# A change to a kernel

A Trainium2 kernel in Tile. Each change is traced through the code before it is run; then its result is given, and at the end why.

## The inputs

From the reference program:

~~~python
D_MODEL = 1024
BATCH = 1
SEQ = 256
DEPTH = 2
GRID_W = 64
CTX_LEN = 256
HEAD_DIM = 64
ROPE_THETA = 10000.0
EPS = 1e-6
N_SUB = 3
N_MOD = 3 * N_SUB
D_FF = 2816
S5_WIDTH = D_MODEL // 2
S5_GROUP = 16
S5_GROUPS = S5_WIDTH // S5_GROUP
S5_STATE = 64
S5_MIN_STEP = 1e-3
S5_MAX_STEP = 1e-1
GA_HEADS = (D_MODEL // 2) // HEAD_DIM
GA_KV = GA_HEADS // 4
AB_IN = S5_WIDTH + (GA_HEADS + 2 * GA_KV) * HEAD_DIM
Q_BLOCK = 128
WIN_HEADS = D_MODEL // HEAD_DIM
WIN_KV = WIN_HEADS // 4
WINDOW = 128
WIN_BLOCK = 128
WIN_IN = (WIN_HEADS + 2 * WIN_KV) * HEAD_DIM
N_EVEN = (DEPTH + 1) // 2
N_ODD = DEPTH // 2
kernel_name = 'hybrid_s5_gqa_swa_macaron_dit'
_drawn_inputs = setup_inputs
def setup_inputs(seed: int = 0) -> dict:
    key = jax.random.key(seed)
    ks = iter(jax.random.split(key, 32))
    f32 = jnp.float32
    def nrm(shape, scale):
        return scale * jax.random.normal(next(ks), shape, f32)
    d = D_MODEL
    g, p, hh = S5_GROUPS, S5_STATE, S5_GROUP
    return {
        'x': nrm((BATCH, SEQ, d), 1.0),
        'c': nrm((BATCH, d), 1.0),
        'ctx': nrm((BATCH, CTX_LEN, d), 1.0),
        'c_ctx': nrm((d,), 1.0),
        'mod_w': nrm((DEPTH, d, N_MOD * d), 0.5 * d ** -0.5),
        'mod_b': nrm((DEPTH, N_MOD * d), 0.01),
        'norm_g': 1.0 + nrm((DEPTH, N_SUB, d), 0.02),
        'ffn_wg': nrm((DEPTH, 2, d, D_FF), d ** -0.5),
        'ffn_wu': nrm((DEPTH, 2, d, D_FF), d ** -0.5),
        'ffn_wd': nrm((DEPTH, 2, D_FF, d), D_FF ** -0.5),
        'w_out': nrm((DEPTH, d, d), d ** -0.5),
        'qk_norm': 1.0 + nrm((DEPTH, 2, HEAD_DIM), 0.02),
        'ab_w_in': nrm((N_EVEN, d, AB_IN), d ** -0.5),
        's5_lam_re': -0.5 + nrm((N_EVEN, 2, g, p), 0.01),
        's5_lam_im': jnp.pi * jnp.arange(p, dtype=f32) + nrm((N_EVEN, 2, g, p), 0.01),
        's5_b_re': nrm((N_EVEN, 2, g, p, hh), (2 * hh) ** -0.5),
        's5_b_im': nrm((N_EVEN, 2, g, p, hh), (2 * hh) ** -0.5),
        's5_c_re': nrm((N_EVEN, 2, g, hh, p), p ** -0.5),
        's5_c_im': nrm((N_EVEN, 2, g, hh, p), p ** -0.5),
        's5_log_step': jax.random.uniform(next(ks), (N_EVEN, 2, g), f32,
                                          math.log(S5_MIN_STEP), math.log(S5_MAX_STEP)),
        's5_d': nrm((N_EVEN, S5_WIDTH), 1.0),
        's5_glu_w': nrm((N_EVEN, 2, S5_WIDTH, S5_WIDTH), S5_WIDTH ** -0.5),
        'win_w_in': nrm((N_ODD, d, WIN_IN), d ** -0.5),
        'win_sink': nrm((N_ODD, WIN_HEADS), 0.5),
    }
def setup_inputs(seed=0):
    import zlib
    import numpy as np
    out = dict(_drawn_inputs(seed))
    spreads = {}
    factors = {'mod_b': 5.682,
     'norm_g': 8.0,
     'qk_norm': 8.0,
     's5_lam_re': 64.0,
     's5_lam_im': 37.736,
     's5_b_re': 51.808,
     's5_b_im': 53.976,
     's5_c_re': 53.112,
     's5_c_im': 55.536,
     's5_log_step': 42.336,
     'win_sink': 8.0}
    for name, (base, spread) in spreads.items():
        noise = np.random.default_rng([zlib.crc32(name.encode()), seed]).standard_normal(out[name].shape)
        drawn = base * np.exp(spread * noise) if base else spread * noise
        out[name] = jnp.asarray(drawn.astype(out[name].dtype))
    for name, factor in factors.items():
        out[name] = (out[name] * factor).astype(out[name].dtype)
    return out
~~~

## The kernel

This version passes the check below. Parts that the changes do not touch are left out, as marked.

~~~python
import math
from contextlib import ExitStack
import numpy as np
import concourse.bass as bass
import concourse.tile as tile
from concourse import mybir
from concourse._compat import with_exitstack
from concourse.masks import make_identity
F32 = mybir.dt.float32
F32R = mybir.dt.float32r
BF16 = mybir.dt.bfloat16
AF = mybir.ActivationFunctionType
# ... lines 13 to 17 left out
KT = D // 128
# ... lines 19 to 22 left out
CTX, LAT = 0, 1
SPAN = [slice(0, 256), slice(256, 512)]
NEG = -1e30
def raw_ap(t, offset, pattern):
    return bass.AP(tensor=t.tensor, offset=t.offset + offset, ap=[list(p) for p in pattern])
@with_exitstack
def hybrid_kernel(ctx: ExitStack, tc: tile.TileContext, x, c, ctx_in, c_ctx, mod_w, mod_b, norm_g, ffn_wg, ffn_wu,
# ... lines 30 to 32 left out
    V, S, G, T = nc.vector, nc.scalar, nc.gpsimd, nc.tensor
    dbg = dbg or {}
    def pool(name, bufs=1, **kw):
        return ctx.enter_context(tc.tile_pool(name=name, bufs=bufs, **kw))
# ... lines 37 to 43 left out
    LOG = (6,)
    LOG = [(("wkv", 1), ("wq", 0, 0), ("wq", 0, 1), ("wq", 1, 0), ("wq", 1, 1), ("wo1", 0), ("wo1", 1))[i] for i in LOG]
    DM = (5,)
    MB = 1
    AE = (1, 1)
    TN = 1
# ... lines 50 to 56 stand in the diff
    TLS = (3, 3)
    SF = (1, 1)
    SO = 1
    MA = 2
    MW = 2
# ... lines 62 to 68 stand in the diff
    WX = 1
    WS = 2
    PG = 1
    ST = (1, 1)
    WK0 = 7
    RM = {(0,2):1,(1,0):1,(2,0):1,(2,2):1,(3,2):1,(4,0):1}
    FL = (1, 3)
    SPL = (1, 1, 1, 1)
    LT = 0
    GT = 3
# ... lines 79 to 85 stand in the diff
    const = pool("const")
# ... lines 87 to 92 stand in the diff
    def ps(name, tag="mm", shape=(128, 512)):
# ... lines 94 to 99 stand in the diff
    V.memset(ones, 1.0)
    mhalf = const.tile([128, 1], F32, name="mhalf")
    V.memset(mhalf, -0.5)
    small = {}
# ... lines 104 to 119 left out
    for s_ in range(2):
# ... lines 121 to 126 left out
    def small_cols():
# ... lines 128 to 130 left out
        S.activation(silc[:, :, 0:2], colsA[:, 0:16].rearrange("p (s k) -> p k s", s=2), AF.Silu)
# ... lines 132 to 137 left out
    class Operand:
        def __init__(self, name):
            self.name, self.t = name, [None, None]
            for half in range(2):
                self.renew(half)
        def renew(self, half, dtype=F32R):
            n = "%s%d" % (self.name, half)
            self.t[half] = hpool.tile([128, 2, 4, 256], dtype, name=n, tag=n)
            return self.t[half]
        def __getitem__(self, ix):
            return self.t[ix[2] // 4][ix[:2] + (ix[2] % 4,) + ix[3:]]
    hh, hl = Operand("hh"), Operand("hl")
    def both(p):
        return p.rearrange("p (a b) -> p a b", a=2)
    def tokens(t):
        return t // 2, slice((t % 2) * 128, (t % 2 + 1) * 128)
    bg = []
    lo_q = []
    def tick(hold=False):
        for _ in range(1):
            if not hold:
                flush()
            for _ in range(lo_rate[0]):
                if lo_q:
                    lo_q.pop(0)[1]()
            for g in list(bg):
                if next(g, "end") == "end":
                    bg.remove(g)
    lo_rate = [2]
# ... lines 167 to 175 left out
            n += 1
        if g in bg:
            bg.remove(g)
    def split(dst_hi, dst_lo, src, eng=None):
# ... lines 180 to 185 stand in the diff
    def fetch():
        while st["fetched"] < len(plan) and st["fetched"] < st["released"] + RB:
            i = st["fetched"]
            kind, key, a, b, srcs = plan[i]
            raw = ring.tile([128, 2048], F32, name="raw", tag="raw", bufs=RB)
            rv = raw[:, 0:a * b].rearrange("p (a b) -> p a b", a=a)
            for dst, src in srcs(rv):
                nc.sync.dma_start(dst, src)
            raws[i] = rv
            st["fetched"] += 1
    def prep(upto):
        while st["prepped"] <= upto and st["prepped"] < st["fetched"]:
            i = st["prepped"]
            kind, key, a, b, srcs = plan[i]
# ... lines 200 to 220 stand in the diff
        while lo_q and lo_q[0][0] <= i:
            lo_q.pop(0)[1]()
    def run_mods(n=None):
        while st["cur"] < len(plan) and plan[st["cur"]][0] == "m" and n != 0:
            n = None if n is None else n - 1
            i = st["cur"]
            fetch()
            mod_chunk(plan[i][1], raws.pop(i))
            st["cur"] += 1
            st["released"] += 1
            fetch()
    def ahead():
        i = st["cur"]
        while i < len(plan) and plan[i][0] != "w":
            i += 1
        prep(i)
    def use_raw(key):
        fetch()
        i = next(i for i in raws if plan[i][1] == key)
        return raws.pop(i)
    def done_raw():
        st["released"] += 1
        fetch()
    def use(key, pre=True, mods=True):
        if mods:
            run_mods()
        while plan[st["cur"]][0] == "s":
            st["cur"] += 1
        i = st["cur"]
        assert plan[i][1] == key, (plan[i][1], key)
        fetch()
        prep(i)
        lo_done(i)
        st["cur"] += 1
        if pre:
            ahead()
        return prepped.pop(i)
    def w_spec(key, w, r0, nr, c0, ncol):
        plan.append(("w", key, nr, ncol, lambda rv: [
# ... lines 260 to 266 left out
    def spread(specs, mods):
# ... lines 268 to 270 left out
        for i, sp in enumerate(specs):
# ... lines 272 to 349 left out
    def mod_gen(l, js, alloc, width):
# ... lines 351 to 353 left out
        raw, ma = {}, {}
# ... lines 355 to 362 left out
        for i, (j, c0, k) in enumerate(items):
            load(i + ahead_)
            for s_ in streams[j]:
# ... lines 366 to 370 left out
                else:
                    V.scalar_tensor_tensor(ma[c0, s_], raw[i], silc[:, k, s_:s_ + 1], ma[c0, s_], op0=OP.mult, op1=OP.add)
            raw.pop(i)
            if k == KT - 1 and c0 == n - 1:
# ... lines 375 to 377 left out
                for s_ in streams[j]:
                    for g in range(4):
                        c1, o = divmod(g * 256, width)
                        T.matmul(pm[32 * g:32 * g + 32, 0:256], one2[:, s_], ma[c1, s_][:, o:o + 256],
                                 start=s_ == streams[j][0], stop=s_ == LAT, tile_position=(0, 32 * g))
# ... lines 383 to 386 left out
    def sq_part(d, s_):
        late = sq_late.setdefault(s_, [])
        if d == 0:
            acc[s_] = tt("acc%d" % s_, [128, 256], bufs=1)
            S.activation(acc[s_], xT[:, d, SPAN[s_]], AF.Square)
            return
        if len(late) == NLATE[s_]:
            G.tensor_add(acc[s_], acc[s_], late.pop(0))
        sq = tt("sq", [128, 256], tag="half", bufs=3)
        S.activation(sq, xT[:, d, SPAN[s_]], AF.Square)
        late.append(sq)
    def norm_gen(l, s, s_, wait=NW, lag=1):
# ... lines 399 to 402 left out
        for t in range(2):
            for i, a in enumerate(parts):
# ... lines 405 to 408 left out
        G.tensor_tensor(rr, rs, mhalf.to_broadcast([128, 2]), op=OP.pow)
# ... lines 410 to 415 left out
        for i in range(KT + lag):
            if i < KT:
                assert (l, 3 * s, i) in mod_done and (l, 3 * s + 1, i) in mod_done
                h[i] = tt("h", [128, 256], tag="hh2", bufs=3)
                V.scalar_tensor_tensor(h[i], xT[:, i, sl], m[:, l, 3 * s + 1, i, s_:s_ + 1], pn[:, 0:256],
                                       op0=OP.mult, op1=OP.mult)
                if lag == 0:
                    yield
            k = i - lag
            if k >= 0:
                b = m[:, l, 3 * s, k, s_:s_ + 1]
                S.activation(hh[:, s_, k], h[k], AF.Identity, bias=b)
                if k % 2 == 0 or lag == 0:
                    V.scalar_tensor_tensor(hl[:, s_, k], h[k], b, hh[:, s_, k].bitcast(F32), op0=OP.add, op1=OP.subtract)
                else:
                    G.tensor_add(h[k], h[k], b.to_broadcast([128, 256]))
                    G.tensor_sub(hl[:, s_, k], h[k], hh[:, s_, k].bitcast(F32))
                yield k
    class Norm:
        def __init__(self, l, s, streams=(CTX, LAT), wait=NW, lag=1):
            self.k = {s_: -1 for s_ in streams}
            self.g = {s_: self.run(l, s, s_, (wait[0] + (len(streams) == 2 and wait[0] > 0 and s_ == LAT), wait[1]), lag)
                      for s_ in streams}
        def run(self, l, s, s_, wait, lag):
            for k in norm_gen(l, s, s_, wait, lag):
# ... lines 441 to 449 stand in the diff
            while self.k[s_] < k:
                next(self.g[s_])
            if k == KT - 1 and self.g[s_] in bg:
                bg.remove(self.g[s_])
        def need_both(self, k):
            for s_ in (CTX, LAT):
                next(self.g[s_])
            for s_ in (CTX, LAT):
                self.need(s_, k)
    def residual(d, psrc, l, j, s_):
        if (l, j, d) not in mod_done:
            flush()
        assert (l, j, d) in mod_done
        sl = SPAN[s_]
        V.scalar_tensor_tensor(xT[:, d, sl], psrc, m[:, l, j, d, s_:s_ + 1], xT[:, d, sl], op0=OP.mult, op1=OP.add)
    def hidden_post(hid, pg, pu, w):
        sg = tt("sg", [128, 512], tag="full", bufs=3)[:, 0:w]
        S.activation(sg, pg, AF.Silu)
# ... lines 468 to 475 left out
    def ffn(l, i, nm, hid, nxt, whole=False):
        mj = 2 if i == 0 else 8
        halves = (None,) if whole else (CTX, LAT)
        for f0, n in FG:
            hidden = []
            for fp in range(f0 // 2, (f0 + n) // 2):
                pss = [ps("pu") for _ in range(4)]
                fsl = [slice(0, 128), slice(128, 256)]
                if fp == 0:
                    if whole:
                        if not SO:
                            run_mods(1)
                        for e in ST:
                            lo_q.pop(0)[1]((V, G)[e])
                        flush()
                        nm.need_both(0)
                        ahead()
                        nm.need_both(1)
                        lo_done(st["cur"])
# ... lines 495 to 498 left out
                    for k, z in steps if whole else ():
                        for s_ in (CTX, LAT):
                            nm.need(s_, k)
# ... lines 502 to 518 left out
                    for hi_ in () if whole else halves:
                        for zs in ((0, 1), (2, 3)):
                            if cu is None and zs[0] == 2:
                                cu = use(("u", l, i, fp), pre=False)
                            for k in range(KT):
                                nm.need(hi_, k)
                                for z in zs:
                                    w = cg if z < 2 else cu
                                    mm3(pss[z][:, SPAN[hi_]], (w[0][:, k, fsl[z % 2]], w[1][:, k, fsl[z % 2]]),
                                        (hh[:, hi_, k], hl[:, hi_, k]), k == 0, k == KT - 1)
                                if hi_ == CTX and zs[0] == 0 and k in FK:
# ... lines 530 to 532 left out
                            if hi_ == 1 and zs[0] == 0:
                                ahead()
                    if not whole:
                        rests = [hidden_post(hid, pss[z], pss[2 + z], 512) for z in range(2)]
                else:
                    rests = []
                    for half, key in enumerate("gu"):
                        w = use((key, l, i, fp))
                        for f in range(2):
                            z = half * 2 + f
                            for k in range(KT):
                                mm3(both(pss[z]), (w[0][:, k, fsl[f]], w[1][:, k, fsl[f]]), (hh[:, :, k], hl[:, :, k]),
# ... lines 545 to 553 left out
            if f0 < 18:
                for dp in range(4):
                    cd = use(("d", l, i, f0, dp))
                    pds = [ps("pd") for _ in range(2)]
                    def part(e, f):
                        es = slice(e * 128, (e + 1) * 128)
                        mm3(pds[e], (cd[0][:, f, es], cd[1][:, f, es]), hidden[f], f == 0, f == n - 1)
                    for e in range(2):
                        for f in range(n - 1 if dp == 0 else n):
                            part(e, f)
                        if dp and e == 0:
                            for s_ in (CTX, LAT):
# ... lines 566 to 571 left out
                    for e in range(2) if dp == 0 else (1,):
                        for s_ in (CTX, LAT):
                            residual(dp * 2 + e, pds[e][:, SPAN[s_]], l, mj, s_)
                    calm_tick()
            else:
# ... lines 577 to 582 stand in the diff
                def part(s_, d, fs):
                    cd = cds[d // 4]
                    es = slice((d % 4) * 128, (d % 4 + 1) * 128)
                    if (s_, d) not in pds:
                        pds[s_, d] = ps("pd")
                    for f in fs:
                        mm3(pds[s_, d][:, 0:256], (cd[0][:, f, es], cd[1][:, f, es]),
                            (hidden[f][0][:, SPAN[s_]], hidden[f][1][:, SPAN[s_]]), f == 0, f == n - 1)
                for d in range(LD):
                    part(CTX, d, range(n - 1))
                for o, (s_, d) in enumerate(order):
# ... lines 594 to 604 stand in the diff
                return nx
    def ffn_last(l, i, nm, hid, gB, xo):
        NP = DFF // 256
        accs = []
        def down(fp, hd):
# ... lines 610 to 612 left out
            order = [(f, t, slice(hf * 512, hf * 512 + 512)) for f in range(2) for t in range(2) for hf in range(2)]
            if fp == NP - 1:
                order = [(f, t, hs) for t in range(2) for hs in (slice(0, 512), slice(512, 1024)) for f in range(2)]
            for f, t, hs in order:
                tl = slice(t * 128, (t + 1) * 128)
# ... lines 618 to 626 left out
        for fp in range(NP):
# ... lines 628 to 630 left out
            fsl = [slice(0, 128), slice(128, 256)]
            if fp == 0:
                for half, key in enumerate("gu"):
                    w = use((key, l, i, fp))
                    for k in range(KT):
                        nm.need(LAT, k)
                        for f in range(2):
                            mm3(pu[f][:, half], (w[0][:, k, fsl[f]], w[1][:, k, fsl[f]]),
                                (hh[:, LAT, k], hl[:, LAT, k]), k == 0, k == KT - 1)
# ... lines 640 to 645 left out
            else:
                for half, key in enumerate("gu"):
                    w = use((key, l, i, fp))
                    for f in range(2):
                        for k in range(KT):
                            mm3(pu[f][:, half], (w[0][:, k, fsl[f]], w[1][:, k, fsl[f]]),
                                (hh[:, LAT, k], hl[:, LAT, k]), k == 0, k == KT - 1)
# ... lines 653 to 665 left out
    def attn_loads():
        nc.gpsimd.dma_start(gains, raw_ap(qk_norm, 0, [[0, 128], [1, 256]]).rearrange("p (l z d) -> p l z d", l=2, z=2))
        nc.gpsimd.dma_start(sinkb[:, 0], raw_ap(win_sink, 0, [[0, 128], [1, 16]]))
        nc.gpsimd.dma_start(rp, rope.rearrange("(t p) z -> p t z", p=128))
    def rope_tables(l):
        for z in range(2):
            for hf in range(2):
                hs = slice(hf * 32, hf * 32 + 32)
                ho = slice(32 - hf * 32, 64 - hf * 32)
# ... lines 675 to 677 left out
    masks = const.tile([128, 3, 128], BF16, name="masks")
    sinkb = const.tile([128, 2, 16], F32, name="sinkb")
    def win_masks():
# ... lines 681 to 686 left out
        G.tensor_copy(masks[:, 0:2], mf)
        G.tensor_copy(masks[:, 2], ident)
        G.tensor_scalar(sinkb[:, 1], sinkb[:, 0], -1.0, None, op0=OP.mult)
    scr = const.tile([128, 1], F32, name="scr")
    def warm(f):
        S.activation(scr, ones, f)
    def rope_from(psrc, nh, l, z, t, eng=V):
# ... lines 694 to 697 left out
        for h in range(nh):
            S.activation(sq[:, h * 64:(h + 1) * 64], pv[:, h], AF.Square, accum_out=ss[:, h:h + 1])
        y = tt("hy", [128, 512], tag="h", bufs=2)[:, 0:w].rearrange("p (h d) -> p h d", d=64)
        if t is None:
            V.tensor_mul(y, pv, gains[:, l, z, None, :].to_broadcast([128, nh, 64]))
        else:
            t2 = tt("ht2", [128, 512], tag="full", bufs=3)[:, 0:w].rearrange("p (h d) -> p h d", d=64)
            for hf in range(2):
                hs = slice(hf * 32, hf * 32 + 32)
                ho = slice(32 - hf * 32, 64 - hf * 32)
                V.tensor_mul(t2[:, :, hs], pv[:, :, ho], ropeS[:, z, None, t, hs].to_broadcast([128, nh, 32]))
            V.tensor_mul(y, pv, ropeC[:, z, None, t, :].to_broadcast([128, nh, 64]))
            eng.tensor_add(y, y, t2)
        return y, ss[:, 0:nh]
    ready = set()
    def q_gen(ap, psrc, l, t, qT, h0, tok, rq, lag=1, eng=V, wait=1, ce=V):
        y, ss = rope_from(psrc, 8, l, 0, t, eng)
        for _ in range(wait):
            yield
        G.tensor_scalar(ss, ss, 64.0 / HD, 64.0 * EPS, op0=OP.mult, op1=OP.add)
        G.tensor_tensor(rq[:, 0], ss, mhalf.to_broadcast([128, 8]), op=OP.pow)
# ... lines 719 to 725 stand in the diff
            yield
        for i0 in (0, 4):
            pt = ps("pqt", "tp")
            for i in range(4):
                T.transpose(pt[:, i * 128:(i + 1) * 128],
                            hls[i0 // 4][:, i].rearrange("p a d -> p (a d)").bitcast(F32), ident)
            S.copy(qT[:, h0 + i0:h0 + i0 + 4, tok], pt.rearrange("p (h q) -> p h q", h=4))
        ready.add(("q", l, h0, tok.start))
    def k_gen(ap, psrc, nh, l, t, kTh, kTl, tok, lag=(1, 1)):
        y, ss = rope_from(psrc, nh, l, 1, t)
        G.tensor_scalar(ss, ss, 1.0 / HD, EPS, op0=OP.mult, op1=OP.add)
        r = tt("hr", [128, nh])
        G.tensor_tensor(r, ss, mhalf.to_broadcast([128, nh]), op=OP.pow)
        for _ in range(lag[0]):
            yield
# ... lines 741 to 747 stand in the diff
            hls.append(hl)
        for _ in range(lag[1]):
            yield
        for i0 in range(0, nh, 2):
            pt = ps("pkt", "tp")
            for i in range(2):
                for z in range(2):
                    T.transpose(pt[:, (z * 2 + i) * 128:(z * 2 + i + 1) * 128],
                                hls[i0 // 2][:, i, 2 * z:2 * z + 2].rearrange("p a d -> p (a d)").bitcast(F32), ident)
# ... lines 757 to 763 stand in the diff
        def scores(u, kvl):
            qcol, kvp, hg0, nkb, msk = units[u]
            nk = nkb * 128
            kv = kvp * 2 + kvl
            l = 0 if sinkb is None else 1
            assert ("q", l, (kv * 4 + hg0) // 8 * 8, qcol.start) in ready
            assert all(("k", l, b * 128) in ready for b in range(nkb))
            scs = []
            mx = tt("mx", [128, 8], bufs=3)
            for i in range(2):
                h = kv * 4 + hg0 + i
                sc = ps("sc")
                T.matmul(sc[:, 0:nk], qT[:, h, qcol], kTh[:, kv, 0:nk], start=True, stop=False)
                if msk is not None:
                    T.matmul(sc[:, msk[1] * 128:(msk[1] + 1) * 128], mask[:, 2], mask[:, msk[0]], start=False, stop=False)
                T.matmul(sc[:, 0:nk], qT[:, h, qcol], kTl[:, kv, 0:nk], start=False, stop=True)
# ... lines 780 to 782 left out
        def softmax(u, kvl, prev):
            if (u, kvl) in state:
                qcol, kvp, hg0, nkb, msk = units[u]
                nk = nkb * 128
                scs, mx, _ = state[u, kvl]
                hs = slice((kvp * 2 + kvl) * 4 + hg0, (kvp * 2 + kvl) * 4 + hg0 + 2)
                rqu = rq[:, qcol.start // 128]
                V.tensor_mul(mx[:, 2:4], mx[:, 0:2], rqu[:, 1, hs])
                if sinkb is not None:
                    V.tensor_tensor(mx[:, 2:4], mx[:, 2:4], sinkb[:, 1, hs], op=OP.min)
                    G.tensor_add(mx[:, 4:6], mx[:, 2:4], sinkb[:, 0, hs])
# ... lines 794 to 800 stand in the diff
                    P.append(p)
                if sinkb is not None:
                    S.activation(sm[:, 2:4], mx[:, 4:6], AF.Exp)
                state[u, kvl] = [P, sm]
            if prev in state:
                P, sm = state[prev]
                nk = units[prev[0]][3] * 128
                if sinkb is not None:
                    V.tensor_add(sm[:, 0:2], sm[:, 0:2], sm[:, 2:4])
                V.reciprocal(sm[:, 4:6], sm[:, 0:2])
                for i in range(2):
                    if sinkb is None and i == 0:
                        S.activation(P[i][:, 0:nk], P[i][:, 0:nk], AF.Copy, scale=sm[:, 4:5])
                        continue
                    (G if i else V).tensor_scalar(P[i][:, 0:nk], P[i][:, 0:nk], sm[:, 4 + i:5 + i], None, op0=OP.mult)
        def transposes(u, kvl):
            P, sm = state[u, kvl]
            nkb = units[u][3]
            pts = pt_slots[pt_n[0] % len(pt_slots)]
            pt_n[0] += 1
            for i in range(2):
                pt = ps("ppt", "tp")
                for kb in range(nkb):
                    T.transpose(pt[:, kb * 128:(kb + 1) * 128], P[i][:, kb * 128:(kb + 1) * 128], ident)
                S.copy(pts[:, 0:nkb, i * 128:(i + 1) * 128], pt[:, 0:nkb * 128].rearrange("p (b q) -> p b q", b=nkb))
            state[u, kvl] = pts
        def values(u):
            qcol, kvp, hg0, nkb, msk = units[u]
# ... lines 829 to 834 left out
            for i in range(2):
                hi, lo = dst(u, i)
                V.tensor_copy(hi, po[:, i * 128:(i + 1) * 128])
                V.tensor_sub(lo, po[:, i * 128:(i + 1) * 128], hi.bitcast(F32))
        n = len(subs)
        l = 0 if sinkb is None else 1
        TL, dp, sf = TLS[l], DP[l], SF[l]
        for s_ in range(n + TL):
# ... lines 843 to 857 left out
    tab_d = dram.tile([2, 128, 2, 1024], F32, name="tab_d")
    tp_d = dram.tile([240, 512], F32, name="tp_d")
    u_d = dram.tile([512, 512], F32, name="u_d")
    def me_ap(blk, z):
# ... lines 862 to 869 stand in the diff
            t2, e2 = t if t2 is None else t2, e2 or e
            e.tensor_mul(orr, ar, br)
            e.tensor_mul(t, ai, bi)
            e.tensor_sub(orr, orr, t)
# ... lines 874 to 878 left out
        def out_dma(dst, src):
            late.append((dst, src))
# ... lines 881 to 883 left out
        rowsP = pt_("rowsP", [32, 3, 128], tag="ats", bufs=2)
        rowsS = pt_("rowsS", [64, 3, 128], tag="Et0")
        lsP = pt_("lsP", [32, 2])
        lsS = pt_("lsS", [64, 1])
        for i, src in enumerate((lam_re, lam_im)):
            dma(rowsP[:, i, :], src[0].rearrange("r (q a) p -> (r q) (a p)", a=2))
            for z in range(2):
                dma(rowsS[:, i, 64 * z:64 * z + 64], src[0].rearrange("r g p -> (r g) p"))
# ... lines 892 to 910 left out
        lam = pt_("lam", [128, 3, 96], tag="ks1")
# ... lines 912 to 916 left out
        s0 = pt_("s0", [128, 5, 96], tag="CT0")
        s1 = pt_("s1", [128, 5, 96], tag="CT1")
# ... lines 919 to 922 left out
        G.tensor_tensor(er, ee.to_broadcast(W), xr, op=OP.pow)
# ... lines 924 to 951 left out
        S.activation(sh, th, AF.Sin, scale=0.5)
# ... lines 953 to 955 left out
        V.tensor_scalar(cs, sh, 1.0, None, op0=OP.add)
# ... lines 957 to 1000 left out
        for i in range(5):
            if i % 2:
                yield
            nxt = [pt_("us%d%d" % (i, z), U32) for z in range(2)]
# ... lines 1005 to 1046 left out
        st = slice(32, 96)
# ... lines 1048 to 1059 left out
        for r in range(2):
# ... lines 1061 to 1084 left out
            for blk in range(8 + LAG):
# ... lines 1086 to 1108 left out
                if blk >= LAG:
# ... lines 1110 to 1116 left out
                    ats = pt_("ats", [128, 512], bufs=2)
# ... lines 1118 to 1215 left out
    def mixer_ab(nm, ap, nxt):
# ... lines 1217 to 1220 left out
        for s_ in (CTX, LAT):
# ... lines 1222 to 1263 left out
        def s5t(name, bufs=1):
# ... lines 1265 to 1313 left out
                s5["py"][qd] = ps("py", "ms")
# ... lines 1315 to 1339 left out
        def gelu(qp, jh):
# ... lines 1341 to 1348 left out
            hi, lo = (z.t[0][:, jh, 2 * qp:2 * qp + 2] for z in (hh, hl))
# ... lines 1350 to 1373 left out
        for ch, t in enumerate(MX):
            at_tick(t, mod_raw, ch)
        at_tick(AH, ahead)
# ... lines 1377 to 1390 left out
        kTh = ap.tile([128, 2, 512], F32R, name="kTh")
        kTl = ap.tile([128, 2, 512], F32R, name="kTl")
        v = ap.tile([128, 4, 128], F32, name="v")
        qT = ap.tile([128, 8, 512], F32R, name="qT", tag="big")
        ckv = use(("abkv",))
        for t in range(4):
            tk = slice(t * 128, (t + 1) * 128)
            pkv = ps("pkv")
            for k in range(KT):
                s_, tl = tokens(t)
                mm3(pkv[:, 0:256], (hh[:, s_, k, tl], hl[:, s_, k, tl]), (ckv[0][:, k], ckv[1][:, k]), k == 0, k == KT - 1)
            S.copy(v[:, t], pkv[:, 128:256])
            bg.append(k_gen(ap, pkv[:, 0:128], 2, 0, t - 2 if t >= 2 else None, kTh, kTl, tk))
# ... lines 1404 to 1408 left out
        rq = ap.tile([128, 4, 2, 8], F32, name="rq")
        cqs = {}
        for t in range(4):
            s_, tl = tokens(t)
            pq = ps("pq")
            for i in range(2):
# ... lines 1415 to 1417 left out
                for k in range(4):
                    kk = i * 4 + k
                    mm3(pq, (hh[:, s_, kk, tl], hl[:, s_, kk, tl]), (cq[0][:, k], cq[1][:, k]), kk == 0, kk == KT - 1)
                if i:
                    bg.insert(bg.index(sg_), q_gen(ap, pq, 0, t - 2 if t >= 2 else None, qT, 0, slice(t * 128, (t + 1) * 128), rq[:, t], QL[t]))
                tick()
        tick()
# ... lines 1425 to 1431 stand in the diff
        def wo(pd, cw, c0, k, s_, first, last):
            mm3(both(pd) if s_ is None else pd, [w[:, k % 4, c0:c0 + 128] for w in cw],
                [cat(z, slice(None) if s_ is None else s_, k) for z in range(2)], first, last)
        wA = use(("wo0", 1, 0))
# ... lines 1436 to 1442 left out
        for c2 in range(2):
            pz = [ps("pz", "tp" if z < 2 else "ms") for z in range(4)]
            for z in range(2):
                if c2 and z == 1:
                    ahead()
                for k in range(4):
                    if c2 and z and k == 2:
                        lo_done(len(plan))
                    for e in range(2):
                        fs = slice((c2 * 2 + e) * 128, (c2 * 2 + e + 1) * 128)
                        mm3(both(pz[e * 2 + z]), (cw[z][0][:, k, fs], cw[z][1][:, k, fs]), (hh[:, :, k], hl[:, :, k]),
                            k == 0, k == 3)
                tick()
            for e in range(2):
                ct = c2 * 2 + e
                sg = tt("sgm", [128, 512], tag="full", bufs=3)
                S.activation(sg, pz[e * 2 + 1], AF.Sigmoid)
# ... lines 1460 to 1466 left out
        for ks in ((0, 1), (2, 3)):
            for d in range(4):
                for k in ks:
                    wo(pds[d], wB, d * 128, k, None, False, k == 3)
                if ks[0]:
                    for s_ in (CTX, LAT):
                        residual(d, pds[d][:, SPAN[s_]], 0, 5, s_)
                        sq_part(d, s_)
                tick()
        wA = use(("wo0", 1, 1), pre=False)
        wB = use(("wo0", 0, 1), pre=False)
        def finish(d, pd, s_):
            residual(d, pd, 0, 5, s_)
            sq_part(d, s_)
            tick()
        for s_ in (CTX, LAT):
            pl = []
            for d in range(4, KT):
                pl.append(ps("pwo")[:, 0:256])
                for k in range(4, 8):
                    wo(pl[-1], wA, (d - 4) * 128, k, s_, k == 4, False)
                tick()
            if s_ == LAT:
                ahead()
            for d in range(4, KT):
# ... lines 1492 to 1499 stand in the diff
        w = win_w_in[0]
        for i in range(2):
            w_spec(("wkv", i), w, 512 * i, 4, 1024, 512)
        for hf in range(2):
            for i in range(2):
                w_spec(("wq", hf, i), w, 512 * i, 4, hf * 512, 512)
        for dp in range(4):
            def srcs(rv, cs_=slice(dp * 256, (dp + 1) * 256)):
# ... lines 1508 to 1515 left out
    def mixer_win(nm, ap, nxt):
        kTh = ap.tile([128, 4, 512], F32R, name="kTh1")
        kTl = ap.tile([128, 4, 512], F32R, name="kTl1")
        v = ap.tile([128, 4, 256], F32, name="v1")
        qT = ap.tile([128, 16, 256], F32R, name="qT1")
        rq = ap.tile([128, 2, 2, 16], F32, name="rq1")
        ckv = [use(("wkv", 0), pre=MW == 0 or WA == 0)]
        pk = [ps("pkv1") for _ in range(4)]
        for s_ in (CTX, LAT):
            for kk in range(KT):
                nm.need(s_, kk)
                if kk == 4 and s_ == CTX:
                    ckv.append(use(("wkv", 1), pre=False))
                for t in (0, 1) if s_ == CTX else (2, 3):
                    tl = tokens(t)[1]
                    mm3(pk[t], (hh[:, s_, kk, tl], hl[:, s_, kk, tl]), (ckv[kk // 4][0][:, kk % 4], ckv[kk // 4][1][:, kk % 4]),
                        kk == 0, kk == KT - 1)
                if s_ == CTX and kk in WK:
                    run_mods(1)
                if s_ == CTX and kk == WA:
                    ahead()
                if s_ == LAT and kk == 3:
                    ahead()
                tick()
            for t in (0, 1) if s_ == CTX else (2, 3):
                S.copy(v[:, t], pk[t][:, 256:512])
                bg.append(k_gen(ap, pk[t][:, 0:256], 4, 1, t - 2 if t >= 2 else None, kTh, kTl,
                                slice(t * 128, (t + 1) * 128), KL[s_]))
        for hf in range(2):
            pq = [ps("pq1") for _ in range(2)]
            for i in range(2):
                cq = use(("wq", hf, i))
                for t in range(2):
                    tl = tokens(t)[1]
                    for k in range(4):
                        kk = i * 4 + k
                        mm3(pq[t], (hh[:, LAT, kk, tl], hl[:, LAT, kk, tl]), (cq[0][:, k], cq[1][:, k]), kk == 0, kk == KT - 1)
                    if i == 1:
                        bg.append(q_gen(ap, pq[t], 1, t, qT, hf * 8, slice(t * 128, (t + 1) * 128),
                                        rq[:, t, :, hf * 8:hf * 8 + 8], KL[2 + hf][t],
                                        (V, G)[QE[hf * 2 + t]], SPL[hf * 2 + t],
                                        (V, None)[QC[hf * 2 + t]]))
                    if not (LT and hf and i and t):
                        tick()
        if WX:
            warm(AF.Exp)
        units = [(slice(qt * 128, (qt + 1) * 128), kvp, hg0, 4, (0, 3) if qt == 0 else (1, 2))
# ... lines 1563 to 1569 stand in the diff
            for e in range(2):
                d = dp * 2 + e
                pd = ps("pwo1")
                for k in range(KT):
                    mm3(pd[:, 0:256], (cw[0][:, k, fsl[e]], cw[1][:, k, fsl[e]]), (hh[:, LAT, k], hl[:, LAT, k]), k == 0, k == KT - 1)
                residual(d, pd[:, 0:256], 1, 5, LAT)
                sq_part(d, LAT)
# ... lines 1577 to 1585 left out
        nm = nxt()
        xo_part(0)
        next(nm.g[LAT])
        prep(st["cur"] + 1)
        xo_part(1)
        nm.need(LAT, KT - 1)
# ... lines 1592 to 1605 left out
    for l, i, j in ((0, 1, 8), (1, 0, None)):
        for n, sp in enumerate(ffn_specs(l, i)):
# ... lines 1608 to 1621 left out
        xnat.append(ring.tile([128, 2048], F32, name="xnat", tag="whi" if t < 2 else "wlo", bufs=2))
# ... lines 1623 to 1626 left out
    for s_ in (CTX, LAT):
# ... lines 1628 to 1644 left out
    with tc.tile_pool(name="hid", bufs=1) as hid, tc.tile_pool(name="prep", bufs=1) as pp:
        nm = Norm(0, 0, wait=(0, 1), lag=0)
# ... lines 1647 to 1655 left out
        def nxt():
# ... lines 1657 to 1663 left out
    with tc.tile_pool(name="mix0", bufs=1) as ap:
        nm = mixer_ab(nm, ap, Norm(0, 2))
    dump("x1")
    with tc.tile_pool(name="hid2", bufs=1) as hid:
        def nxt(s_, tables=None):
# ... lines 1669 to 1676 left out
    with tc.tile_pool(name="mix1", bufs=1) as ap:
        nm, pxs = mixer_win(nm, ap, lambda: Norm(1, 2, (LAT,), wait=(0, 1)))
    dump("x4")
    with tc.tile_pool(name="hid3", bufs=1) as hid:
# ... lines 1681 to 1716 left out
    for i, (shape, dtype) in enumerate(_OUTS):
# ... lines 1718 to 1722 left out
~~~

## The check

Each version is built for the chip and then run in the instruction-level simulator with its race detector on. The run must end, and the outputs must be finite and agree with the reference within bounds. A version can fail by a data race, a semaphore race, a deadlock, NaN or inf, wrong values, a read of memory that it has not written, or a refusal by the build. The simulator fills memory that was never written with NaN and refuses most reads of bytes that still belong to an earlier tile. Tile gives a tile its slot at its first write; tiles of one tag take their slots in the order in which the code first writes them, while other ready work may be reordered; a deadlock over slots is found when the kernel is built.

## Change 1, to the kernel above

~~~diff
--- before.py
+++ after.py
@@ -50,7 +50,7 @@
     TG = 0
     ML = 1
     CN = 1
-    NLATE = (1, 2)
+    NLATE = (1, 3)
     WU = 0
     MX = ()
     DP = (0, 0)
@@ -62,7 +62,7 @@
     AB1 = 6
     WA = 2
     IL = 0
-    NW = (1, 1)
+    NW = (0, 2)
     LD = 3
     KC = 0
     QC = (0, 1, 0, 0)
@@ -79,7 +79,6 @@
     GN = 1
     AH = 26
     KL = ((3, 7), (1, 2), (2, 3), (1, 1))
-    PB = (8, 6)
     TBB = 3
     SB = 1
     ctx.enter_context(tc.manual_schedule())
@@ -87,6 +86,7 @@
     resid = pool("resid")
     hpool = pool("hpool")
     ring = pool("ring")
+    xw = pool("xw")
     tmp = pool("tmp")
     psum = pool("psum", space=PSUM)
     dram = pool("dram", space=DRAM)
@@ -94,6 +94,11 @@
         return psum.tile(list(shape), F32, name=name, tag=tag, bufs={"mm": 4, "tp": 2, "ms": 2}[tag])
     def tt(name, shape, tag=None, bufs=2, dtype=F32):
         return tmp.tile(list(shape), dtype, name=name, tag=tag or name, bufs=bufs)
+    xn = [0]
+    def xt_(name, shape, dtype=F32, i=None):
+        if i is None:
+            i = xn[0] = (xn[0] + 1) % 8
+        return xw.tile(list(shape), dtype, name=name, tag="x%d" % i)
     ident = const.tile([128, 128], F32, name="ident")
     make_identity(nc, ident)
     ones = const.tile([128, 1], F32, name="ones")
@@ -180,6 +185,7 @@
         (S.copy if eng is None else eng.tensor_copy)(dst_hi, src)
         V.tensor_sub(dst_lo, src, dst_hi.bitcast(F32))
     RB = 3
+    FIRST = (("abu", 0), ("g", 0, 1, 0), ("g", 1, 0, 0), ("wkv", 0), ("g", 1, 1, 0))
     plan = []
     st = {"cur": 0, "fetched": 0, "released": 0, "prepped": 0}
     raws, prepped = {}, {}
@@ -200,21 +206,35 @@
             if kind != "w":
                 st["prepped"] += 1
                 continue
-            hi = ring.tile([128, 2048], F32R, name="whi", tag="whi", bufs=2)
-            lo = ring.tile([128, 2048], F32R, name="wlo", tag="wlo", bufs=2)
             n = a * b
             raw = raws.pop(i)
-            v = [t[:, 0:n].rearrange("p (a b) -> p a b", a=a) for t in (hi, lo)]
-            np_ = 4 if lo_rate[0] == 1 else 2
-            for j in range(np_):
-                js = slice(j * a // np_, (j + 1) * a // np_)
-                S.copy(v[0][:, js], raw[:, js])
-                lo_q.append((i, lambda eng=G if key in LOG else V, js=js, v=v, raw=raw, a=a: lo_part(js, v, raw, a, eng)))
+            if key in FIRST:
+                assert n == 2048
+                np_ = 4
+                v = [Pieces(z, a, b) for z in ("fhi", "flo")]
+                pieces = list(zip(v[0].t, v[1].t))
+            else:
+                hi = ring.tile([128, 2048], F32R, name="whi", tag="whi", bufs=2)
+                lo = ring.tile([128, 2048], F32R, name="wlo", tag="wlo", bufs=2)
+                v = [t[:, 0:n].rearrange("p (a b) -> p a b", a=a) for t in (hi, lo)]
+                np_ = 4 if lo_rate[0] == 1 else 2
+                pieces = [[t[:, j * a // np_:(j + 1) * a // np_] for t in v] for j in range(np_)]
+            for j, (ph, pl_) in enumerate(pieces):
+                src = raw[:, j * a // np_:(j + 1) * a // np_]
+                S.copy(ph, src)
+                lo_q.append((i, lambda eng=G if key in LOG else V, ph=ph, pl_=pl_, src=src, last=j == np_ - 1:
+                             lo_part(ph, pl_, src, last, eng)))
             prepped[i] = v
             st["prepped"] += 1
-    def lo_part(js, v, raw, a, eng):
-        eng.tensor_sub(v[1][:, js], raw[:, js], v[0][:, js].bitcast(F32))
-        if js.stop == a:
+    class Pieces:
+        def __init__(self, name, a, b):
+            self.n = a // 4
+            self.t = [xt_(name, [128, a // 4, b], F32R, 2 * j + (name == "flo")) for j in range(4)]
+        def __getitem__(self, ix):
+            return self.t[ix[1] // self.n][(ix[0], ix[1] % self.n) + ix[2:]]
+    def lo_part(ph, pl_, src, last, eng):
+        eng.tensor_sub(pl_, src, ph.bitcast(F32))
+        if last:
             st["released"] += 1
             fetch()
     def lo_done(i):
@@ -441,9 +461,6 @@
                 if k is not None:
                     self.k[s_] = k
                 yield
-        def push(self, s_):
-            if 0 <= self.k[s_] < KT - 1:
-                self.need(s_, self.k[s_] + 1)
         def start(self, s_):
             bg.append(self.g[s_])
         def need(self, s_, k):
@@ -577,6 +594,7 @@
                 cds = [use(("d", l, i, f0, dp), pre=dp == 0) for dp in range(2)]
                 nx = nxt()
                 lo_rate[0] = 1
+                ahead()
                 order = [(s_, d) for hf in range(2) for s_ in (CTX, LAT) for d in range(4 * hf, 4 * hf + 4)] if IL else \
                     [(s_, d) for s_ in (CTX, LAT) for d in range(KT)]
                 pds = {}
@@ -594,11 +612,9 @@
                     part(s_, d, (n - 1,) if o < LD else range(n))
                     residual(d, pds.pop((s_, d))[:, 0:256], l, mj, s_)
                     sq_part(d, s_)
-                    if s_ == LAT and d == 3:
-                        ahead()
+                    if s_ == LAT and d == 5:
+                        prep(st["cur"] + 1)
                     tick()
-                    if s_ == LAT:
-                        nx.push(CTX)
                     if d == KT - 1:
                         nx.start(s_)
                 lo_rate[0] = 2
@@ -719,7 +735,7 @@
         G.tensor_scalar(rq[:, 1], rq[:, 0], -1.0, None, op0=OP.mult)
         hls = []
         for i0 in (0, 4):
-            hl = ap.tile([128, 4, 2, 64], F32R, name="qhl", tag="qhl", bufs=2 if l == 0 else 4)
+            hl = ap.tile([128, 4, 2, 64], F32R, name="qhl", tag="qhl", bufs=2) if l == 0 else xt_("qhl", [128, 4, 2, 64], F32R)
             split(hl[:, :, 0], hl[:, :, 1], y[:, i0:i0 + 4], ce)
             hls.append(hl)
         for _ in range(lag):
@@ -741,7 +757,7 @@
         V.tensor_mul(y, y, r[:, :, None].to_broadcast([128, nh, 64]))
         hls = []
         for i0 in range(0, nh, 2):
-            hl = ap.tile([128, 2, 4, 64], F32R, name="khl", tag="P", bufs=PB[l])
+            hl = xt_("khl", [128, 2, 4, 64], F32R)
             yy = y[:, i0:i0 + 2, None, :].to_broadcast([128, 2, 2, 64])
             (S.copy if KC & 1 + l else V.tensor_copy)(hl[:, :, 0:2], yy)
             V.tensor_sub(hl[:, :, 2:4], yy, hl[:, :, 0:2].bitcast(F32))
@@ -757,7 +773,7 @@
             S.copy(kTh[:, i0:i0 + 2, tok], pt[:, 0:256].rearrange("p (h q) -> p h q", h=2))
             S.copy(kTl[:, i0:i0 + 2, tok], pt[:, 256:512].rearrange("p (h q) -> p h q", h=2))
         ready.add(("k", l, tok.start))
-    def attention(ap, units, qT, rq, kTh, kTl, v, dst, pt_slots, mask=None, sinkb=None, pbufs=4):
+    def attention(ap, units, qT, rq, kTh, kTl, v, dst, pt_slots, mask=None, sinkb=None):
         subs = [(u, kvl) for u in range(len(units)) for kvl in range(2)]
         state = {}
         pt_n = [0]
@@ -794,7 +810,7 @@
                 sm = tt("smx", [128, 8], bufs=3)
                 P = []
                 for i in range(2):
-                    p = ap.tile([128, 512], F32, name="P", tag="P", bufs=pbufs)
+                    p = xt_("P", [128, 512])
                     S.activation(p[:, 0:nk], scs[i][:, 0:nk], AF.Exp, bias=mx[:, 2 + i:3 + i],
                                  scale=rqu[:, 0, hs.start + i:hs.start + i + 1],
                                  accum_out=sm[:, i:i + 1])
@@ -862,8 +878,16 @@
         return me_d[blk // 2][:, blk % 2].rearrange("p e b z n -> p (e b) z n")[:, :, z, :]
     rho8 = const.tile([128, 32], F32, name="rho8")
     def s5_prep(pp):
+        xi = {"CT0": 0, "CT1": 1, "ks0": 2, "ks1": 3, "Et0": 4, "Et1": 5}
+        na = [0]
         def pt_(name, shape, tag=None, bufs=1):
-            return pp.tile(list(shape), F32, name=name, tag=tag or name, bufs=bufs)
+            tag = tag or name
+            if tag == "ats":
+                na[0] += 1
+                return xt_(name, shape, F32, 6 + na[0] % 2)
+            if tag in xi:
+                return xt_(name, shape, F32, xi[tag])
+            return pp.tile(list(shape), F32, name=name, tag=tag, bufs=bufs)
         E = G
         def cmul(orr, oi, ar, ai, br, bi, t, e=None, t2=None, e2=None):
             e = e or E
@@ -1425,7 +1449,7 @@
         units = [(slice(qt * 128, (qt + 1) * 128), 0, hg0, 4 if qt >= 2 else 2, None) for qt in range(4) for hg0 in (0, 2)]
         attention(ap, units, qT, rq, kTh, kTl, v,
                   lambda u, i: tuple(z[:, u // 4, 4 + units[u][2] + i, tokens(u // 2)[1]] for z in (hh, hl)),
-                  [z[:, s_] for z in (hh.renew(0, F32), hl.renew(0, F32)) for s_ in (CTX, LAT)], pbufs=PB[0])
+                  [z[:, s_] for z in (hh.renew(0, F32), hl.renew(0, F32)) for s_ in (CTX, LAT)])
         gc = ap.tile([128, 2, 2, 4, 256], F32R, name="gc", tag="big")
         def cat(z, s_, k):
             return (hh, hl)[z][:, s_, k] if k >= 4 else gc[:, z, s_, k]
@@ -1492,8 +1516,6 @@
                 for k in range(4):
                     wo(pl[d - 4], wB, (d - 4) * 128, k, s_, False, k == 3)
                 finish(d, pl[d - 4], s_)
-                if s_ == LAT:
-                    nxt.push(CTX)
             nxt.start(s_)
         return nxt
     def win_specs():
@@ -1563,7 +1585,7 @@
                  for kvp in range(2) for qt in range(2) for hg0 in (0, 2)]
         attention(ap, units, qT, rq, kTh, kTl, v,
                   lambda u, i: tuple(z[:, LAT, units[u][1] * 4 + units[u][2] + i, units[u][0]] for z in (hh, hl)),
-                  [ap.tile([128, 4, 256], F32, name="pts%d" % i) for i in range(4)], mask=masks, sinkb=sinkb, pbufs=PB[1])
+                  [ap.tile([128, 4, 256], F32, name="pts%d" % i) for i in range(4)], mask=masks, sinkb=sinkb)
         fsl = [slice(0, 128), slice(128, 256)]
         for dp in range(4):
             cw = use(("wo1", dp))
~~~

### Trace

1. Hunks in order.
 - `NLATE` (1,2)→(1,3): number of live `sq` tiles (tag "half", 3 buffers).
 - `NW` (1,1)→(0,2): the norm generators' default waits.
 - `PB` is deleted and pool `xw` added, with `xt_` giving tags x0..x7, one slot each, round robin or by index.
 - `FIRST`, `Pieces`, `prep`, `lo_part`: five first weights go to eight x tiles instead of whi/wlo.
 - `push` and its two calls are removed. The ffn tail calls `ahead()` early and `prep(st["cur"] + 1)` at LAT d 5.
 - `qhl` (l=1), `khl` and `P` move to x tags. `pbufs` is dropped.
 - `s5_prep` tags CT0..Et1 go to x0..x5, and "ats" to x6/x7.

2. Names and shapes. A piece is [128, a/4, b] with a*b = 2048, so 512 words or 2048 bytes. P is [128,512], qhl 4·2·64 = 512 words, and khl 2·4·64 = 512 words. Printed s5 shapes are no larger: s0 has 480 words, lam 288, ats 512. Every printed read of `PB` and `pbufs` is removed, as are both printed `push` calls. `Norm` reads `NW` after its assignment. Closed.

3. Indexing of `Pieces`. `w[0][:, k, fsl[f]]` gives ix = (slice, k, slice). With a=8, n=2: k=0 → tile 0 row 0, k=3 → tile 1 row 1, k=7 → tile 3 row 1. For wkv a=4, n=1, and `ckv[0][0][:, kk % 4]` gives (slice, 3) → tile 3 row 0. Hi tags are x0,x2,x4,x6 and lo tags x1,x3,x5,x7, all distinct. Each `S.copy(ph, src)` is emitted before its `lo_part`, and `use` runs `lo_done(i)` before returning. The abu reads are left out. The `ST` call passes the engine positionally, and `eng` is still the lambda's first parameter. F32R outputs on S and V match the old form.

4. `released` accounting. The last of four pieces has `last=j == np_ - 1`, so each raw is released once, after its fourth subtraction is issued. Early binding of ph, pl_, src and last in the lambda is correct. Closed.

5. Ring slots in the ffn tail. `cds` occupies both whi slots. Does the early `ahead()` need a third? The next first weights ("abu",0), ("g",1,0,0) and ("wkv",0) are in `FIRST`, so they use x tags. At LAT d 5, `prep(st["cur"] + 1)` may take a ring slot. Order is CTX 0..7, then LAT 0..7, and `cds[0]` serves d<4, so its last read, LAT d 3, is already issued. One slot can therefore free. If mod chunks precede in the plan, `prep` skips them or stops at `fetched`. Closed.

6. x tags against wkv pieces in `mixer_win`. The LAT loop still reads `ckv[0]` at kk 0..3. The khl of CTX could land earlier and block V ahead of the norm's V work. `KL[0]` = (3,7): k_gen's calls 1, 2, 3 yield after LAT kk 0, 1, 2. Call 4, at the tick after the kk 3 matmuls, writes khl. The pieces' last reads precede it in code. Closed exactly by the lag of 3.

7. Round robin of eight, counting ticks from LAT kk 0 as tick 1.
 - CTX khl a1..a4 are written at tick 4; lag 7 transposes them at tick 11.
 - LAT khl a5..a8 are written at tick 10 and transposed at tick 12.
 - q hf 0 t 0 starts at tick 11 and takes a9,a10 at tick 12, reusing a1,a2 after tick 11; it transposes at 14.
 - q hf 0 t 1 takes a11,a12 at tick 13 and transposes at 16.
 - q hf 1 t 0 takes a13,a14 at tick 16, reusing a5,a6.
 - q hf 1 t 1 takes a15,a16 one call later, unless some P tiles take indices first.
 
 P formerly rotated over 6 buffers. With two qhl interleaved, distance 8 still reaches P n−6. In mixer 0, P and khl rotated over 8 before and do so now. Closed for the printed lines; the attention step loop is left out.

8. Remaining x users. ("g",0,1,0) is prepared by the LAT `ahead()` of mixer_ab, after all P and khl reads. ("g",1,1,0) comes after mixer_win's attention. s5 tags map one to one with depth 1, and ats alternates between two slots as before. Whether s5_prep is drained before the tail's `ahead()` depends on `nxt`, whose lines are left out. The order "`nx = nxt()` … `ahead()`" is printed, but no fault can be read from it.

9. Live `sq` tiles. In the ffn tail, CTX finishes first. `nx.start(CTX)` precedes LAT d 0, which uses only `acc`; with wait 0 the CTX parts should be read at that tick, before LAT's first `sq` (the wait lines are left out). LAT then holds at most three. In mixer_ab, however, d 0..3 alternate streams:
 - d 1: one CTX, one LAT.
 - d 2: CTX pops one and adds one; LAT holds 2.
 - d 3: CTX again holds one, while LAT has 2, which is not 3, so it pops nothing and takes a third.
 
 That makes four live against `bufs=3`. With NLATE 2 the total was exactly three.

10. Is that a cycle? LAT d 3's square on ACT waits for a slot. The earliest release is `G.tensor_add(acc[s_], acc[s_], late.pop(0))` of CTX d 4, issued later in code on GpSimd. It reads CTX d 3's square, already written, and `acc[CTX]`. It does not read pwo, the residual of d 4, or the blocked square. PE and V may stall for weight copies behind ACT, but no printed GpSimd instruction between them depends on those: in this stretch lo parts go to V, since the `LOG` key is ("wo1",1). Other ready work may pass the blocked write, so the add runs, frees the slot and ACT continues. A strictly serial issue would make this a slot deadlock; what `tc.manual_schedule()` imposes is not printed, nor are mod_gen's middle lines. In finish, LAT d 4 pops at length 3, and CTX's last square is read after `nxt.start(CTX)`, whose next tick comes before LAT d 4. The add chain closes.

11. Norm timing. CTX's total wait stays 2. LAT loses the extra yield because `wait[0] > 0` is false. Without `push`, `need` still advances the generator. hh CTX is rewritten only after the CTX wo reads are issued. GpSimd touches only SBUF in the changed lines, as the Trainium skill requires in "PSUM — Partial Sum Buffer".

12. Space. xw adds 16384 bytes. mix0 loses 8 P slots (16384), mix1 loses 6 P and 4 qhl (20480), and prep loses the moved tags. Only hid2 and hid3 grow, and there the prep pool is absent. The total cannot be formed.

13. Weighing. The riskiest access is the fourth `sq` in mixer_ab. It closes through the independent GpSimd add in `sq_part`, provided that add may issue past the blocked ACT write; otherwise the build reports a slot deadlock. The x-tag handover closes through `KL` and the issued reads. The forecast is a pass, with deadlock the main alternative.

Verdict before the run: it passes the check (chance of passing: 60 in 100).

### Result

The version deadlocked.

~~~text
DeadlockException: Deadlock detected!
Tile sq_6355 (needed by I-6356, InstActivation from kernel.py::416) is waiting for a slot of tag 'half' of pool 'tmp' (bufs=3); all of that tag's slots are held by sq_6253, sq_6266, sq_6279.
Tile raw_6531 (needed by I-6532, InstDMACopy from kernel.py::199) is waiting for a slot of tag 'raw' (without tag= or offset=, a tile's tag is its name) of pool 'ring' (bufs=3); all of that tag's slots are held by raw_6173, raw_6211, raw_6287.
If the tiles on a line above must be live at the same time, raise bufs= for their tag or give some of them another tag.
  line 1741, in kernel: with tile.TileContext(nc) as tc:
~~~

## Trying a fix

Step 9 found the overfull tag "half": sq_6253, sq_6266 and sq_6279 fit LAT's squares d 1 to 3, and sq_6355 CTX's d 4. Step 10 missed that CTX d 5's GpSimd add precedes LAT's pop. The raw_6531 line likely follows. `NLATE` must return to two; more buffers touch unprinted users.

~~~diff
--- before.py
+++ after.py
@@ -51,5 +51,5 @@
     ML = 1
     CN = 1
-    NLATE = (1, 3)
+    NLATE = (1, 2)
     WU = 0
     MX = ()
~~~

With two late squares for LAT, the alternating loop of mixer_ab holds at most one CTX and two LAT squares, which is exactly the three buffers of "half". CTX d 4 first pops its own square and takes that slot. No bytes are added. The x tags, `NW` and the early `ahead()` remain; a slot cycle or a space limit in left-out lines could still have been hidden behind this message, so a pass is likely but not sure. Chance of passing: 72 in 100.

The patched version passed the check.

The pass confirms that restoring `NLATE = (1, 2)` cures the fault for the check; the patched version was not run on a chip. It does not test the order on GpSimd apart, nor the reading of raw_6531. LAT's third late square is given up. "`NLATE` must return to two" is too strong: a fourth buffer was not tried, and "unprinted users" of the tag guesses at left-out lines. The message also names another tag as a way out, and that was not tried either.

## Why change 1 failed

A slot comes free only when the last access to its tile, here a read, has run, and that reader may stand behind a blocked one on its own engine. The slot rule is the builder's; the counts come from `sq_part` and the two loops of `mixer_ab`. Before the change, the 2 in `NLATE` made LAT pop at d 3, so two LAT squares and one CTX square fitted `bufs=3`.

On a chip. The build stops while the instructions are being ordered, so no program exists and nothing reaches a chip.

The trace in hindsight. Step 10 went wrong. Step 9 rightly counted four live squares, but step 10 followed only LAT d 3's wait and stopped at "the add runs, frees the slot and ACT continues". It did not ask what the next square would find.

"No printed GpSimd instruction between them depends on those" was tested only for CTX d 4's add. The release needed next is LAT d 4's add. The printed loop around `finish` takes all CTX d before any LAT d, so CTX d 5's add, which reads CTX d 4's square and so needs the blocked tile, stands in front of it on GpSimd.

Step 10's remark that strictly serial issue would already deadlock at LAT d 3 holds only for one order over all engines. Under an order per engine CTX d 4's add needs nothing blocked, and the deadlock comes one square later. Step 10's "The add chain closes" and step 13's forecast of a pass are false. Step 13 did name the right alternative. The tick counts of step 7 recount correctly, and the patched version passed with the x tags, `NW` and the early `ahead()` as the change has them.

To carry over. When a change lets one stream keep more tiles of a shared tag, follow the slots past the first wait to the next first write, and check whether the releasing read stands, on its own engine, behind an instruction that needs the blocked tile, directly or through other instructions.
